# A change to a kernel

A Trainium2 kernel in Tile. Each change is traced through the code before it is run; then its result is given, and at the end why.

## The inputs

From the reference program:

~~~python
D_MODEL = 1024
BATCH = 1
SEQ = 256
DEPTH = 2
CHUNK = 64
Q_BLOCK = 128
HEAD_DIM = 64
N_HEADS_FOX = 6
N_HEADS_SB = 5
N_HEADS_DSA = 5
W_FOX = N_HEADS_FOX * HEAD_DIM
W_SB = N_HEADS_SB * HEAD_DIM
W_DSA = N_HEADS_DSA * HEAD_DIM
KV_LATENT = 128
N_IDX_HEADS = 4
IDX_DIM = 64
TOPK_MAX = 256
ROPE_THETA = 500000.0
ROPE_DIM = HEAD_DIM // 4
D_FF = 2816
N_BRANCH = 3
EPS = 1e-6
D_IN = 3 * W_FOX + N_HEADS_FOX + 3 * W_SB + W_DSA + KV_LATENT + N_IDX_HEADS * IDX_DIM + IDX_DIM + N_IDX_HEADS + N_BRANCH * D_MODEL
SWA_Q_HEADS = 8
SWA_KV_HEADS = 2
SWA_WINDOW = 128
MOBA_HEADS = 8
MOBA_BLOCK = 256
MOBA_TOPK = 3
MOBA_Q_CHUNK = 32
D_FF_2 = 4 * D_MODEL
ROPE_THETA_2 = 10000.0
NORM_EPS = 1e-6
NEG_INF = -1e30
SWA_Q_W = SWA_Q_HEADS * HEAD_DIM
SWA_KV_W = SWA_KV_HEADS * HEAD_DIM
MOBA_W = MOBA_HEADS * HEAD_DIM
IN_SPLITS = [SWA_Q_W, SWA_KV_W, SWA_KV_W, MOBA_W, MOBA_W, MOBA_W, D_MODEL, D_MODEL]
IN_W = int(sum(IN_SPLITS))
_drawn_inputs = setup_inputs
def setup_inputs(seed=0):
    out = dict(first_inputs(seed))
    for name, value in second_inputs(seed + 1).items():
        if name != "x":
            out[name + "_2"] = value
    return out
def setup_inputs(seed=0):
    import zlib
    import numpy as np
    out = dict(_drawn_inputs(seed))
    spreads = {}
    factors = {'g_kv_latent': 7.096,
     'g_idx_k': 3.031,
     'g_ffn2': 4.048,
     'g_final': 2.805,
     'rms_mix_2': 8.0,
     'q_norm_swa_2': 8.0,
     'k_norm_swa_2': 8.0,
     'q_norm_moba_2': 8.0,
     'k_norm_moba_2': 8.0,
     'swa_sinks_2': 8.0}
    for name, (base, spread) in spreads.items():
        noise = np.random.default_rng([zlib.crc32(name.encode()), seed]).standard_normal(out[name].shape)
        drawn = base * np.exp(spread * noise) if base else spread * noise
        out[name] = __import__('jax').numpy.asarray(drawn.astype(out[name].dtype))
    for name, factor in factors.items():
        out[name] = (out[name] * factor).astype(out[name].dtype)
    return out
~~~

## The kernel

This version passes the check below. Parts that the changes do not touch are left out, as marked.

~~~python
from contextlib import ExitStack
import concourse.bass as bass
import concourse.tile as tile
from concourse import mybir
from concourse._compat import with_exitstack
F32 = mybir.dt.float32
F32R = mybir.dt.float32r
BF16 = mybir.dt.bfloat16
I32 = mybir.dt.int32
AF = mybir.ActivationFunctionType
ALU = mybir.AluOpType
AX = mybir.AxisListType
PSUM = bass.MemoryType.PSUM
D = 1024
DFF = 2816
EPS = 1e-6
NEG = -1e30
BLOCKED = -3.0e38
TAKEN = -3.4e38
MAGIC = 12582912.0
NBUF = 8
NRAW = 4
NS4 = 14
NS2 = 18
LEAD = 6
SKEW_2 = 7
SKEW_1 = 6
JOB_GAP = 2
PREP_WAIT = 5
SEL_WAIT = 2
FIRST_GATES = 3
TAIL_SKEW = 3
LAST_CUTS = (0, 512, 768, 1024)
CHORE_PACE = (2, 3)
UP_WAIT = 2
ACT_WAIT = 3
P_WAIT = 4
MERGE_WAIT = 3
PT_WAIT = 3
ROPE_WAIT = 5
PI = 3.1415925
TWO_PI = (6.28125, 0.0019350051879882812, 3.0199159819567e-07)
COLS = {}
_n = 0
for _l in range(2):
    for _k in ("g_ffn1", "g_mix", "g_ffn2"):
        COLS[_k, _l] = _n
        _n += 8
    COLS["g_kv_latent", _l] = _n
    _n += 1
COLS["c_2"] = _n
_n += 8
COLS["is_scale"] = _n
_n += 1
NCOLS = _n
@with_exitstack
def tile_kernel(ctx: ExitStack, tc: tile.TileContext, a, out, stages=99):
    nc = tc.nc
    V, S, T, G = nc.vector, nc.scalar, nc.tensor, nc.gpsimd
    def pool(name, bufs, **kw):
        return ctx.enter_context(tc.tile_pool(name=name, bufs=bufs, **kw))
    const = pool("const", 1)
    rawp = pool("rawp", NRAW)
    hip = pool("hip", NBUF)
    lop = pool("lop", NBUF)
    s4p = pool("s4p", NS4)
    s2p = pool("s2p", NS2)
    small = pool("small", 6)
    mmp = pool("mmp", 3, space=PSUM)
    trp = pool("trp", 5, space=PSUM)
    dram = pool("dram", 1, space=bass.MemoryType.DRAM)
    ctx.enter_context(tc.manual_schedule())
    def slab4(shape, dt=F32):
        return s4p.tile(shape, dt, name="s4", tag="s4")
    def slab2(shape, dt=F32):
        return s2p.tile(shape, dt, name="s2", tag="s2")
    def bank():
        return trp.tile([128, 512], F32, name="tr")
    def row(name, l, n):
        ap = a[name]
        return bass.AP(tensor=ap.tensor, offset=ap.offset + l * ap.shape[-1], ap=[[0, 128], [1, n]])
    def bc(ap, shape):
        return ap.to_broadcast(shape)
    def tk(t):
        return slice(t * 128, (t + 1) * 128)
    x = [const.tile([128, D], F32, name=f"x{t}") for t in range(2)]
    ident = const.tile([128, 128], F32, name="ident")
    cols = const.tile([128, NCOLS], F32, name="cols")
    tri = const.tile([128, 512], F32, name="tri")
    nhalf = const.tile([128, 32], F32, name="nhalf")
    identb = const.tile([128, 128], BF16, name="identb")
    masks = const.tile([128, 5, 128], BF16, name="masks")
    trir = const.tile([128, 2, 128], F32R, name="trir")
    rope1 = const.tile([128, 2, 2, 16], F32, name="rope1")
    sin2 = const.tile([128, 2, 2, 32], F32, name="sin2")
    mods = [dram.tile([12, 512], F32, name=f"mods{l}") for l in range(2)]
    modd = [dram.tile([12, 512], F32, name=f"modd{l}") for l in range(2)]
    one = const.tile([128, 32], F32, name="one")
    csil = const.tile([128, 8], F32, name="csil")
    rowb = const.tile([128, 2, 96], F32, name="rowb")
    ZERO, CAUSAL, PREV, STRICT_T = 0, 1, 2, 4
    def gcol(name, l):
        c = COLS[name, l]
        return cols[:, c:c + 8]
    def setup_late():
        yield 10
        S.activation(csil, cols[:, COLS["c_2"]:COLS["c_2"] + 8], AF.Silu)
        spawn(chores())
        mk = slab2([128, 3, 128])
        pi = small.tile([128, 2], I32, name="pi")
        pf = small.tile([128, 2], F32, name="pf")
        inv = small.tile([128, 32], F32, name="inv")
        for dst, src in ((tri, a["tri"]), (mk, a["masks"]), (rope1, a["rope1"]), (pi, a["pos"]), (inv, bc(a["inv"][None, :], [128, 32]))):
            nc.sync.dma_start(out=dst, in_=src)
            yield 2
        for l in range(2):
            for c, n, nm in ((0, 6, "b_forget"), (8, 8, "swa_sinks_2"), (32, 64, "g_idx_k")):
                nc.sync.dma_start(out=rowb[:, l, c:c + n], in_=row(nm, l, n))
                yield 2
        yield 8
        V.memset(masks[:, 0], 0.0)
        V.tensor_copy(masks[:, 1:3], mk[:, 0:2])
        V.tensor_copy(masks[:, 3], mk[:, 0])
        V.tensor_copy(masks[:, 4], mk[:, 2])
        V.tensor_copy(trir, tri[:, 256:512].rearrange("p (a b) -> p a b", a=2))
        V.tensor_copy(identb, ident)
        for l in range(2):
            V.tensor_scalar(rowb[:, l, 16:24], rowb[:, l, 8:16], -1.0, None, op0=ALU.mult)
        V.tensor_copy(pf, pi)
        w = slab2([128, 3, 2, 32])
        ang, n, nh = w[:, 0], w[:, 1], w[:, 2]
        for t in range(2):
            V.tensor_scalar(ang[:, t], inv, pf[:, t:t + 1], None, op0=ALU.mult)
        for first in (True, False):
            V.tensor_scalar(n, ang, 0.15915494309189535, MAGIC, op0=ALU.mult, op1=ALU.add)
            V.tensor_scalar(n, n, -MAGIC, None, op0=ALU.add)
            if first:
                V.tensor_scalar(nh, n, 1.0 / 4096, MAGIC, op0=ALU.mult, op1=ALU.add)
                V.tensor_scalar(nh, nh, -MAGIC, 4096.0, op0=ALU.add, op1=ALU.mult)
                V.tensor_sub(n, n, nh)
            for c in TWO_PI:
                if first:
                    V.scalar_tensor_tensor(ang, nh, -c, ang, op0=ALU.mult, op1=ALU.add)
                V.scalar_tensor_tensor(ang, n, -c, ang, op0=ALU.mult, op1=ALU.add)
            yield 2
        V.tensor_scalar(nh, ang, 1.5707963267948966, None, op0=ALU.add)
        V.tensor_scalar(n, nh, PI, -6.283185307179586, op0=ALU.is_gt, op1=ALU.mult)
        V.tensor_add(nh, nh, n)
        V.tensor_scalar(nh, nh, PI, -PI, op0=ALU.min, op1=ALU.max)
        V.tensor_scalar(ang, ang, PI, -PI, op0=ALU.min, op1=ALU.max)
        S.activation(sin2[:, :, 0], nh, AF.Sin)
        S.activation(sin2[:, :, 1], ang, AF.Sin)
        spawn(launcher())
    chains = []
    jobs = []
    def spawn(gen):
        chains.append([0, gen])
    def step():
        for c in list(chains):
            if c[0] > 1:
                c[0] -= 1
                continue
            try:
                c[0] = next(c[1]) or 1
            except StopIteration:
                chains.remove(c)
    def launcher():
        while True:
            kind = next((k for k in jobs if k[0]()), None)
            while kind is not None and kind[2]:
                spawn(kind[2].pop(0)())
                yield kind[1]
            if kind is not None:
                jobs.remove(kind)
            yield 1
    def transposes(src, n=128):
        pt = trp.tile([128, 4, 128], F32, name="tr")
        for i, s in enumerate(src):
            T.transpose(pt[:n, i, :], s, ident)
        return pt
    def chunks(src, k):
        return [src[:, i * 128:(i + 1) * 128] for i in range(k)]
    class HT:
        def __init__(self, sizes=None):
            self.q, self.done = {}, set()
            self.at = [(i, j) for i, n in enumerate(sizes or [4] * 8) for j in range(n)]
        def tile(self, i):
            if i not in self.q:
                self.q[i] = (slab4([128, 4, 256], F32R), slab4([128, 4, 256], F32R))
            return self.q[i]
        def put(self, i, t, src, n=4):
            h, l = self.tile(i)
            S.activation(h[:, :n, tk(t)], src, AF.Copy)
            yield 1
            V.tensor_sub(l[:, :n, tk(t)], src, h[:, :n, tk(t)].bitcast(F32))
            self.done.add((i, t))
        def ready(self, kc, t):
            return (self.at[kc][0], t) in self.done
        def get(self, kc, t, p):
            i, j = self.at[kc]
            h, l = self.q[i]
            return h[:p, j, tk(t)], l[:p, j, tk(t)]
    class Block:
        def __init__(self, ap, K, n0, n, h, after, skew=0, second=None):
            self.ap, self.K, self.n0, self.n, self.h, self.after, self.skew = ap, K, n0, n, h, after, skew
            self.ps = {}
            self.cols = [(n0, 0, n)] if second is None else [(n0, 0, n // 2), (second, n // 2, n // 2)]
            self.rows = [min(128, K - k) for k in range(0, K, 128)]
    plan = []
    class Prep:
        def __init__(self, kind, A=None, sh=None, gB=None):
            self.kind, self.A, self.sh, self.gB = kind, A, sh, gB
            self.y = {}
            self.hT = HT()
            w = const.tile([128, 2, 8], F32, name=f"prep{len(preps)}")
            preps.append(self)
            self.ms = w
            self.r = [w[:, t, 4:5] for t in range(2)]
        def square(self, t, nh, o=0):
            S.activation(slab2([128, 512], BF16), x[t][:, nh * 512:(nh + 1) * 512], AF.Square, scale=1.0 / 32,
                         accum_out=self.ms[:, t, o + nh:o + nh + 1])
        def rsqrt(self, t):
            ms = self.ms[:, t]
            V.tensor_scalar(ms[:, 0:1], ms[:, 0:1], ms[:, 1:2], EPS, op0=ALU.add, op1=ALU.add)
            G.tensor_tensor(self.r[t], ms[:, 0:1], nhalf[:, 0:1], op=ALU.pow)
        def half(self, t, nh):
# ... lines 227 to 229 left out
            if self.kind == 1:
                if nh == 1:
                    self.rsqrt(t)
                yield 2 if nh else 6
                yield from self.put(t, nh, xs)
                return
# ... lines 236 to 243 left out
            if self.kind == "final":
# ... lines 245 to 248 left out
                rr = ms[:, 5:6]
            else:
                self.rsqrt(t)
            zs = []
# ... lines 253 to 261 left out
            if self.kind == "final":
                for i in range(2):
                    xs = x[t][:, i * 512:(i + 1) * 512]
                    V.tensor_scalar(xs, xs, self.r[t], None, op0=ALU.mult)
        def put(self, t, nh, src):
            pt = transposes(chunks(src, 4))
            yield 1
            tmp = slab2([128, 4, 128])
            V.tensor_tensor(tmp, pt, bc(self.A[:, nh * 4:nh * 4 + 4, None], [128, 4, 128]), op=ALU.mult)
            yield from self.hT.put(nh, t, tmp)
        def direct(self, t, nh, pt, js, first=0):
            h, l = self.hT.tile(nh)
            for j in js:
                S.activation(h[:, j, tk(t)], pt[:, j - first], AF.Copy, scale=self.A[:, nh * 4 + j:nh * 4 + j + 1])
            yield
            for j in js:
                V.scalar_tensor_tensor(l[:, j, tk(t)], pt[:, j - first], self.A[:, nh * 4 + j:nh * 4 + j + 1], h[:, j, tk(t)].bitcast(F32),
                                       op0=ALU.mult, op1=ALU.subtract)
            self.hT.done.add((nh, t))
    preps = []
    def chores():
        nxt = None
        for l in range(2):
            w = a["w_ada_2"][l].rearrange("(p k) n -> p k n", k=8)
            for s in range(12):
                for k in range(8):
                    raw, nxt = nxt, (slab2([128, 512]), k, l, s)
                    nc.sync.dma_start(out=nxt[0], in_=w[:, k, s * 512:(s + 1) * 512])
                    yield CHORE_PACE[k % len(CHORE_PACE)]
                    while busy:
                        yield 1
                    if raw is not None:
                        accumulate(*raw)
        yield 2
        accumulate(*nxt)
    accs = []
    def accumulate(raw, k, l, s):
        c = csil[:, k:k + 1]
        if k == 0:
            accs.append(slab2([128, 512]))
            V.tensor_scalar(accs[0], raw, c, None, op0=ALU.mult)
        else:
            V.scalar_tensor_tensor(accs[0], raw, c, accs[0], op0=ALU.mult, op1=ALU.add)
        if k == 7:
            spawn(reduce_slice(l, s, accs.pop()))
    def reduce_slice(l, s, acc):
        held.append(acc)
        if s % 4 < 3:
            return
# ... lines 311 to 313 left out
        ps = bank()
        for i in range(4):
            T.matmul(ps[32 * i:32 * i + 32], one, held[i], start=True, stop=True)
        held.clear()
        yield 1
        m = slab2([128, 512])
# ... lines 320 to 334 left out
        mod_done.add(l)
    held = []
    mod_done = set()
    busy = []
    def mod_row(dst, l, v):
        assert l in mod_done
        for h in range(2):
            g = slab2([128, 512])
            nc.sync.dma_start(out=g, in_=modd[l][v * 2 + h:v * 2 + h + 1, :].to_broadcast([128, 512]))
            dst.append(g)
    def plan_ffn(l, prep, w_gu, w_down, nxt, before_down=None):
        sizes = [4, 4, 4, 4, 4, 2]
        aT = HT(sizes)
        for j in range(6):
            n, c0 = sizes[j] * 128, sum(sizes[:j]) * 128
            sg = {}
            def silu(t, ps, n=n, sg=sg):
                sg[t] = slab2([128, 512])
                S.activation(sg[t][:, :n], ps[:, :n], AF.Silu, scale=prep.r[t])
                yield
            def mul(t, ps, n=n, sg=sg, j=j):
                act = slab2([128, 512])
                V.scalar_tensor_tensor(act[:, :n], ps[:, :n], prep.r[t], sg.pop(t)[:, :n], op0=ALU.mult, op1=ALU.mult)
                yield ACT_WAIT
                pt = transposes(chunks(act, n // 128))
                yield 1
                yield from aT.put(j, t, pt[:, :n // 128], n // 128)
            def both(t, ps, silu=silu, mul=mul):
                yield from silu(t, ps[:, 0:256])
                yield from mul(t, ps[:, 256:512])
            if n == 256:
                plan.append(Block(w_gu[l], D, c0, 512, prep.hT, both, second=DFF + c0))
            else:
                plan.append(Block(w_gu[l], D, c0, n, prep.hT, silu, skew=SKEW_1 * (j == 0)))
                plan.append(Block(w_gu[l], D, DFF + c0, n, prep.hT, mul))
        if before_down:
            before_down()
        for nh in range(2):
            def add(t, ps, nh=nh):
                xs = x[t][:, nh * 512:(nh + 1) * 512]
                V.scalar_tensor_tensor(xs, ps, 0.5, xs, op0=ALU.mult, op1=ALU.add)
                yield from nxt.half(t, nh)
            if nh and nxt.kind == "final":
                plan.append(lambda: busy.append(1))
            plan.append(Block(w_down[l], DFF, nh * 512, 512, aT, add))
    TS = ((0, 128), (128, 256))
    PLAIN = masks[:, CAUSAL], masks[:, ZERO:CAUSAL + 1].rearrange("p a b -> p (a b)")
    WINDOW = masks[:, CAUSAL], masks[:, PREV:PREV + 2].rearrange("p a b -> p (a b)")
    def softmax_heads(qk, mask, scales, deliver, sinks=None):
        sps = [bank() for _ in qk]
        for t, (c0, w) in enumerate(TS):
            for sp, (q, k_) in zip(sps, qk):
                T.matmul(sp[:, c0:c0 + w], q[:, tk(t)], k_[:, 0:w], start=True, stop=True)
        yield 1
        sts, Ps = [], []
        for i, sp in enumerate(sps):
            st = small.tile([128, 8], F32, name="st")
            mx, ngm = st[:, 0:2], st[:, 2:4]
            P = slab2([128, 384])
            for t, (c0, w) in enumerate(TS):
                V.tensor_tensor_reduce(P[:, c0:c0 + w], sp[:, c0:c0 + w], mask[t], 1.0, -3.0e38, op0=ALU.add, op1=ALU.max,
                                       accum_out=mx[:, t:t + 1])
            for t in range(2):
                sc = scales[i](t)[1]
                if sinks is None:
                    V.tensor_scalar(ngm[:, t:t + 1], mx[:, t:t + 1], sc, None, op0=ALU.mult)
                else:
                    V.tensor_scalar(ngm[:, t:t + 1], mx[:, t:t + 1], sc, sinks[i][1], op0=ALU.mult, op1=ALU.min)
            sts.append(st)
            Ps.append(P)
        yield 1
        for i, (st, P) in enumerate(zip(sts, Ps)):
            ngm, sm, es = st[:, 2:4], st[:, 4:6], st[:, 6:8]
            for t, (c0, w) in enumerate(TS):
                S.activation(P[:, c0:c0 + w], P[:, c0:c0 + w], AF.Exp, bias=ngm[:, t:t + 1], scale=scales[i](t)[0],
                             accum_out=sm[:, t:t + 1])
            if sinks is not None:
                S.activation(es, ngm, AF.Exp, bias=sinks[i][0])
        yield 1
        for st, P in zip(sts, Ps):
            mx, sm, es = st[:, 0:2], st[:, 4:6], st[:, 6:8]
            if sinks is not None:
                V.tensor_add(sm, sm, es)
            V.reciprocal(mx, sm)
            for t, (c0, w) in enumerate(TS):
                V.tensor_scalar(P[:, c0:c0 + w], P[:, c0:c0 + w], mx[:, t:t + 1], None, op0=ALU.mult)
        yield P_WAIT
        pts = [transposes(chunks(P, 3)) for P in Ps]
        yield 1
        PTs = []
        for pt in pts:
            PT = slab2([128, 384])
            S.activation(PT, pt[:, 0:3].rearrange("p a b -> p (a b)"), AF.Copy)
            PTs.append(PT)
        yield PT_WAIT
        for i, PT in enumerate(PTs):
            yield from deliver(i)(PT)
    EIGHTH = lambda t: (0.125, -0.125)
    def halves(n):
        return [slice(64 * e, 64 * e + 64) for e in range(n)]
    class Pairs(HT):
        def __init__(self, heads):
            super().__init__()
            self.n, self.held, self.got = heads, [], 0
        def ready(self, kc, t):
            return self.got == self.n
        def put_head(self, h, PT, v0, v1):
            self.held.append((PT, v0, v1))
            if h % 2 == 0 and h < self.n - 1:
                return
            held, self.held = self.held, []
            ps = bank()
            halves = [(ps[o:o + 64], *e) for o, e in zip((0, 64), held)]
            for p, PT, v0, v1 in halves:
                T.matmul(p[:, 0:256], v0, PT[:, 0:256], start=True, stop=False)
            for p, PT, v0, v1 in halves:
                T.matmul(p[:, 128:256], v1, PT[:, 256:384], start=False, stop=True)
            n = 64 * len(held)
            hi, lo = self.tile(0)
            if n < 128:
                for z in (hi, lo):
                    G.memset(z[n:128, h // 2].bitcast(F32), 0.0)
            yield 1
            S.activation(hi[:n, h // 2], ps[:n, 0:256], AF.Copy)
            yield 1
            V.tensor_sub(lo[:n, h // 2], ps[:n, 0:256], hi[:n, h // 2].bitcast(F32))
            self.got += len(held)
    def plan_mixer(l, prep, nxt):
        w = a["w_in"][l]
        hT, r = prep.hT, prep.r
        F = {}
        flags = set()
        def rope(v, t, heads):
            s = slab2([128, 2, 6, 16])
            z = v[:, :, 0:16]
            for cs in range(2):
                V.tensor_tensor(s[:, cs, :heads], z, bc(rope1[:, t, cs, None, :], [128, heads, 16]), op=ALU.mult)
            V.tensor_sub(v[:, :, 0:8], s[:, 0, :heads, 0:8], s[:, 1, :heads, 8:16])
            V.tensor_add(v[:, :, 8:16], s[:, 0, :heads, 8:16], s[:, 1, :heads, 0:8])
        def idx(t, ps):
            if t == 0:
                F["iT"] = slab4([128, 4, 256])
                F["wi"] = const.tile([128, 2, 8], F32, name=f"wi{l}")
                F["wkv"] = slab2([128, 128])
                nc.sync.dma_start(out=F["wkv"], in_=a["w_kv_up"][l])
            wi = F["wi"][:, t]
            iT = F["iT"]
            I = slab2([128, 512])
            S.activation(I[:, 0:448], ps[:, 0:448], AF.Copy, scale=r[t])
            S.activation(wi[:, 0:4], ps[:, 448:452], AF.Copy, scale=r[t])
            yield 1
            if t == 0:
                for u in range(2):
                    V.tensor_scalar(r8[u], r[u], 0.125, None, op0=ALU.mult)
            jk = slab2([128, 128])
            ms = wi[:, 4:6]
            V.scalar_tensor_tensor(jk, I[:, 0:128], 1.0 / 128, I[:, 0:128], op0=ALU.mult, op1=ALU.mult, accum_out=ms[:, 0:1])
            V.scalar_tensor_tensor(jk[:, :64], I[:, 384:448], 1.0 / 64, I[:, 384:448], op0=ALU.mult, op1=ALU.mult, accum_out=ms[:, 1:2])
            V.tensor_scalar(ms, ms, EPS, None, op0=ALU.add)
            G.tensor_tensor(wi[:, 6:8], ms, nhalf[:, 0:2], op=ALU.pow)
            yield 2
            V.scalar_tensor_tensor(I[:, 384:448], I[:, 384:448], wi[:, 7:8], rowb[:, l, 32:96], op0=ALU.mult, op1=ALU.mult)
            rope(I[:, 128:448].rearrange("p (h d) -> p h d", d=64), t, 5)
            V.tensor_copy(I[:, 448:512], I[:, 384:448])
            yield 2
            pt = transposes(chunks(I, 4))
            yield 1
            c = COLS["g_kv_latent", l]
            S.activation(iT[:, 3, tk(t)], pt[:, 0], AF.Copy, scale=cols[:, c:c + 1])
            S.activation(iT[:, 0:3, tk(t)], pt[:, 1:4], AF.Copy)
            flags.add(("idx", t))
            if t == 1:
                spawn(index_scores())
        def index_scores():
# ... lines 509 to 512 left out
            for i in range(6):
                if i in (0, 2):
                    sps[i], sps[i + 1] = bank(), bank()
                    for t, (c0, wd) in enumerate(TS):
                        for e, rows in enumerate(halves(2)):
                            T.matmul(sps[i + e][:, c0:c0 + wd], iT[rows, i // 2, tk(t)], iT[rows, 2, 0:wd], start=True, stop=True)
                if 1 <= i < 5:
                    rls[i - 1] = slab2([128, 384])
                    S.activation(rls[i - 1], sps.pop(i - 1)[:, 0:384], AF.Relu)
                if i >= 2:
                    rl = rls.pop(i - 2)
                    for t, (c0, wd) in enumerate(TS):
                        A, c = acc[:, c0:c0 + wd], F["wi"][:, t, i - 2:i - 1]
                        if i == 2:
                            V.tensor_scalar(A, rl[:, c0:c0 + wd], c, None, op0=ALU.mult)
                        else:
                            V.scalar_tensor_tensor(A, rl[:, c0:c0 + wd], c, A, op0=ALU.mult, op1=ALU.add)
                yield 1
            for t, (c0, wd) in enumerate(TS):
                V.memset(acc[0:64, c0 + wd - 64:c0 + wd], BLOCKED)
            for _ in range(8):
                for t, (c0, wd) in enumerate(TS):
                    m8 = small.tile([128, 8], F32, name="m8")
                    V.max(out=m8, in_=acc[:, c0:c0 + wd])
                    V.match_replace(out=acc[:, c0:c0 + wd], in_to_replace=m8, in_values=acc[:, c0:c0 + wd], imm_value=TAKEN)
                    yield 1
            F["sel"] = slab2([128, 384], BF16)
# ... lines 540 to 543 left out
        def qc(t, ps):
            Q = slab2([128, 512])
# ... lines 546 to 551 left out
            kv = bank()
            T.matmul(kv[:, 0:128], F["iT"][:, 3, tk(t)], F["wkv"], start=True, stop=True)
            yield 1
            rk = F["wi"][:, t, 6:7]
# ... lines 556 to 566 left out
        def dsa_pair(h0):
            sel, vc, qcT = F["sel"], F["vc"], F["qcT"]
            return softmax_heads([(qcT[o, h0 // 2], qcT[o, 3]) for o in halves(min(2, 5 - h0))], (sel[:, 0:128], sel[:, 128:384]),
                                 (EIGHTH, EIGHTH), lambda i: lambda PT: yc.put_head(h0 + i, PT, vc[:, 0], vc[:, 1]))
        yb = Pairs(5)
        r8 = [prep.ms[:, t, 6:7] for t in range(2)]
        def sb_side(name, scale):
            def f(t, ps):
                if t == 0:
                    F[name] = slab4([128, 4, 256])
                z = slab2([128, 320])
                S.activation(z, ps[:, :320], AF.Copy, scale=scale[t])
                yield 3
                pt = transposes(chunks(z, 2))
                T.transpose(pt[:64, 2], z[:, 256:320], ident)
                yield 1
                S.activation(F[name][:, 0:2, tk(t)], pt[:, 0:2], AF.Copy)
                S.activation(F[name][:64, 2, tk(t)], pt[:64, 2], AF.Copy)
                flags.add((name, t))
            return f
        def value(name, n):
            def f(t, ps):
                F[name, t] = slab2([128, 512])
                S.activation(F[name, t][:, :n], ps[:, :n], AF.Copy, scale=r[t])
                flags.add((name, t))
                yield
            return f
        def sb_pair(h0):
            n = min(2, 5 - h0)
            zs = [bank() for _ in range(n)]
            qk = [(F["qb"][o, h0 // 2], F["kb"][o, h0 // 2]) for o in halves(n)]
            for z, (q_, k_) in zip(zs, qk):
                T.matmul(z[:, 0:256], k_[:, 0:128], q_[:, 0:256], start=True, stop=False)
            for z, (q_, k_) in zip(zs, qk):
                T.matmul(z[:, 256:384], k_[:, 128:256], q_[:, 128:256], start=False, stop=False)
            for z in zs:
                T.matmul(z.rearrange("p (a b) -> p a b", a=2)[:, :, 0:128], identb, bc(masks[:, STRICT_T, None, :], [128, 2, 128]),
                         start=False, stop=True)
            yield 1
            es, parts_ = [], []
# ... lines 607 to 612 left out
            yield 2
            for z, e in zip(zs, es):
                hi, lo = slab2([128, 384], F32R), slab2([128, 384], F32R)
                V.scalar_tensor_tensor(e, z[:, 0:384], 0.0, e, op0=ALU.max, op1=ALU.add)
                S.activation(hi, e, AF.Copy)
                V.tensor_sub(lo, e, hi.bitcast(F32))
                parts_.append((hi, lo))
            yield 2
            for z, (hi, lo) in zip(zs, parts_):
                for p in (hi, lo):
                    T.matmul(z[:, 0:384], trir[:, 0], p, start=False, stop=False, skip_group_check=True)
                    T.matmul(z[:, 128:256], trir[:, 1], p[:, 256:384], start=False, stop=p is lo, skip_group_check=True)
            yield 1
            ats = []
# ... lines 627 to 630 left out
            yield 1
            for h, at in zip((h0, h0 + 1), ats):
                yield from yb.put_head(h, at, F["vb", 0][:, h * 64:(h + 1) * 64], F["vb", 1][:, h * 64:(h + 1) * 64])
        ya = Pairs(6)
        vf = value("va", 390)
        def va(t, ps):
# ... lines 637 to 640 left out
            f = small.tile([128, 2, 6], F32, name="f")
            fa = small.tile([128, 2, 6], F32, name="fa")
# ... lines 643 to 653 left out
            ps = bank()
            T.matmul(ps[:, 0:6], tri[:, 0:128], f[:, 0], start=True, stop=True)
            T.matmul(ps[:, 8:14], tri[:, 128:256], f[:, 0], start=True, stop=False)
            T.matmul(ps[:, 8:14], tri[:, 0:128], f[:, 1], start=False, stop=True)
            yield 2
            F["c8"] = small.tile([128, 2, 8], F32, name="c8")
# ... lines 660 to 696 left out
        def begin():
            busy.append(1)
            S.preload_act_table_set("natural_log_exp_and_others")
            jobs.append((lambda: "sel" in flags and have("qc")(), 2 * JOB_GAP, [lambda h=h: dsa_pair(h) for h in (0, 2, 4)]))
            jobs.append((have("qb", "kb", "vb"), 6, [lambda h=h: sb_pair(h) for h in (0, 2, 4)]))
            jobs.append((have("qa", "ka", "va"), 2 * JOB_GAP, [lambda h=h: fox_pair(h) for h in (0, 2, 4)]))
        plan.append(begin)
        plan.append(Block(w, D, 2438, 452, hT, idx, skew=SKEW_1))
# ... lines 705 to 711 left out
        def fox_pair(h0):
            return softmax_heads([(F["q" + e][:, h0 // 2], F["k" + e][:, h0 // 2]) for e in "eo"], PLAIN, (EIGHTH, EIGHTH),
                                 lambda i: lambda PT: ya.put_head(h0 + i, PT, *(F["va", u][:, (h0 + i) * 64:(h0 + i + 1) * 64] for u in range(2))))
        def have(*names):
            return lambda: all((n, t) in flags for n in names for t in range(2))
        gates, mT = {}, HT()
        def gate(i, nh):
            def f(t, ps):
                gates[i, nh, t] = slab2([128, 512])
                S.activation(gates[i, nh, t], ps, AF.Copy, scale=r[t])
                yield
            plan.append(Block(w, D, 2890 + i * D + nh * 512, 512, hT, f))
# ... lines 724 to 729 left out
            def add(t, ps, nh=nh):
                xs = x[t][:, nh * 512:(nh + 1) * 512]
                V.tensor_add(xs, ps, xs)
                yield from nxt.half(t, nh)
            plan.append(Block(a["w_out"][l], D, nh * 512, 512, mT, add))
        plan.append(busy.clear)
    def plan_merge(nh, branches, gates, mT):
        mg = {}
        def sigmoids():
            for b in branches:
                for t in range(2):
                    g = gates[b[3], nh, t]
                    S.activation(g, g, AF.Sigmoid)
                    yield 1
        plan.append(lambda: spawn(sigmoids()))
        for j, (y, wu, K, i) in enumerate(branches):
            def f(t, ps, i=i, j=j):
                g = gates.pop((i, nh, t))
                V.tensor_tensor(g, ps, g, op=ALU.mult)
                if j:
                    V.tensor_add(mg[t], mg[t], g)
                else:
                    mg[t] = g
                if j == len(branches) - 1:
                    yield MERGE_WAIT
                    pt = transposes(chunks(mg.pop(t), 4))
# ... lines 756 to 759 left out
    def plan_tables(l, F):
        NM = ("q_norm_swa_2", "k_norm_swa_2", "q_norm_moba_2", "k_norm_moba_2")
        def tables():
            F["tabs"] = slab4([128, 4, 2, 2, 2, 32])
            gs = slab2([128, 4, 64])
            for i, nm in enumerate(NM):
                nc.sync.dma_start(out=gs[:, i], in_=row(nm, l, 64))
            yield 16
            for i in range(4):
                for t in range(2):
                    for cs in range(2):
                        V.tensor_tensor(F["tabs"][:, i, t, cs], gs[:, i].rearrange("p (a b) -> p a b", a=2),
                                        bc(sin2[:, t, cs, None, :], [128, 2, 32]), op=ALU.mult)
                yield 2
        plan.append(lambda: spawn(tables()))
    def plan_mix2(l, prep, nxt, F, before_out):
        w = a["w_in_2"][l]
        hT = prep.hT
        flags = set()
        def moments(src, heads, dst):
            n = heads * 64
            sq = slab2([128, 512])
            S.activation(sq[:, :n], src, AF.Square, scale=0.125)
            yield 1
            V.tensor_reduce(dst, sq[:, :n].rearrange("p (h d) -> p h d", d=64), axis=AX.X, op=ALU.add)
            V.tensor_scalar(dst, dst, EPS, None, op0=ALU.add)
            G.tensor_tensor(dst, dst, nhalf[:, :heads], op=ALU.pow)
        def rotated(src, heads, t, i, dst):
            s1, s2 = slab2([128, 8, 2, 32]), slab2([128, 8, 2, 32])
            for cs, o in ((0, s1), (1, s2)):
                tab = F["tabs"][:, i, t, cs].rearrange("p a b -> p (a b)")
                V.tensor_tensor(o[:, :heads].rearrange("p h a b -> p h (a b)"), src,
                                bc(tab[:, None, :], [128, heads, 64]), op=ALU.mult)
            V.tensor_sub(dst[:, :, 0], s1[:, :heads, 0], s2[:, :heads, 1])
            V.tensor_add(dst[:, :, 1], s1[:, :heads, 1], s2[:, :heads, 0])
        def q_side(name, i):
            def f(t, ps):
                if t == 0:
                    F[name] = slab4([128, 4, 256])
                    F[name, "r"] = const.tile([128, 2, 2, 8], F32, name=f"{name}r{l}")
# ... lines 800 to 813 left out
        def normed(src, heads, t, i, y):
            rr = small.tile([128, 8], F32, name="rr")
            xn = slab2([128, 8, 64])
            z = xn[:, :heads].rearrange("p h d -> p (h d)")
            S.activation(z, src, AF.Copy)
            yield from moments(z, heads, rr[:, :heads])
            yield 2
            V.tensor_tensor(xn[:, :heads], xn[:, :heads], bc(rr[:, :heads, None], [128, heads, 64]), op=ALU.mult)
            rotated(xn[:, :heads], heads, t, i, y)
        def ka(t, ps):
# ... lines 824 to 828 left out
            yield from normed(ps[:, 0:128], 2, t, 1, y[:, 0:2])
            V.tensor_copy(y[:, 4:6], bc(y[:, 0:1], [128, 2, 2, 32]))
            V.tensor_copy(y[:, 6:8], bc(y[:, 1:2], [128, 2, 2, 32]))
            yield ROPE_WAIT
            pt = transposes(chunks(y[:, 4:8].rearrange("p h a b -> p (h a b)"), 2))
# ... lines 834 to 836 left out
        def kb(t, ps):
            if t == 0:
                F["kb"] = slab4([128, 4, 256])
            y = slab2([128, 8, 2, 32])
            yield from normed(ps, 8, t, 3, y)
            yield ROPE_WAIT
            pt = transposes(chunks(y.rearrange("p h a b -> p (h a b)"), 4))
            yield 1
            S.activation(F["kb"][:, :, tk(t)], pt, AF.Copy)
            flags.add(("kb", t))
        def vb(t, ps):
            F["vb", t] = slab2([128, 512])
            S.activation(F["vb", t], ps, AF.Copy)
            flags.add(("vb", t))
            yield
        ya, yb = Pairs(8), Pairs(8)
        def scales(name, h):
            return lambda t: (F[name, "r"][:, t, 0, h:h + 1], F[name, "r"][:, t, 1, h:h + 1])
        def swa_pair(h0):
            g = h0 // 4
            return softmax_heads([(F["qa"][o, h0 // 2], F["ka"][o, g]) for o in halves(2)], WINDOW,
                                 [scales("qa", h0 + i) for i in range(2)],
                                 lambda i: lambda PT: ya.put_head(h0 + i, PT, *(F["va"][:, u, g * 64:g * 64 + 64] for u in range(2))),
                                 [(rowb[:, l, 8 + h:9 + h], rowb[:, l, 16 + h:17 + h]) for h in (h0, h0 + 1)])
        def moba_pair(h0):
            return softmax_heads([(F["qb"][o, h0 // 2], F["kb"][o, h0 // 2]) for o in halves(2)], PLAIN,
                                 [scales("qb", h0 + i) for i in range(2)],
                                 lambda i: lambda PT: yb.put_head(h0 + i, PT, *(F["vb", u][:, (h0 + i) * 64:(h0 + i + 1) * 64] for u in range(2))))
        def have(*names):
            return lambda: all((n, t) in flags for n in names for t in range(2))
# ... lines 867 to 870 left out
        def gate(i, nh):
            def f(t, ps):
                gates[i, nh, t] = slab2([128, 512])
                S.activation(gates[i, nh, t], ps, AF.Copy)
                yield
            plan.append(Block(w, D, 2304 + i * D + nh * 512, 512, hT, f))
# ... lines 877 to 892 left out
    def plan_res(w, K, hT, gt, nxt, cuts=(0, 512, 1024)):
        for c, e in zip(cuts, cuts[1:]):
            def add(t, ps, c=c, e=e):
                xs = x[t][:, c:e]
                tmp = slab2([128, 512])[:, :e - c]
                V.tensor_tensor(tmp, ps[:, :e - c], gt[c // 512][:, c % 512:c % 512 + e - c], op=ALU.mult)
                V.tensor_add(xs, xs, tmp)
                if nxt == "out":
                    nc.sync.dma_start(out=out[0, tk(t), c:e], in_=xs)
                elif nxt:
                    yield from nxt(t, c // 512)
                yield
            if e == 1024 and nxt:
                plan.append(lambda: busy.append(1))
            plan.append(Block(w, K, c, e - c, hT, add))
    def plan_mlp2(l, prep, gt, nxt, before_down=None, cuts=(0, 512, 1024)):
        for part in range(2):
            uT = HT()
            for j in range(4):
                def up(t, ps, j=j, uT=uT):
                    u = slab2([128, 512])
                    S.activation(u, ps, AF.Relu)
                    S.activation(u, u, AF.Square)
                    yield UP_WAIT
                    pt = transposes(chunks(u, 4))
                    yield 1
                    yield from uT.put(j, t, pt)
                plan.append(Block(a["w_up_2"][l], D, part * 2048 + j * 512, 512, prep.hT, up, skew=SKEW_2 * (part == 0 and j == 0)))
            if part and before_down:
                before_down()
            plan_res(a["w_down_2"][l][part * 2048:(part + 1) * 2048], 2048, uT, gt, nxt if part else None, cuts if part else (0, 512, 1024))
    F2 = [{}, {}]
    p_ffn = [Prep(1, gcol("g_ffn1", 0))]
    p = p_ffn[0]
    for l in range(2):
# ... lines 928 to 933 left out
        gB = []
        q = Prep(1, gcol("g_ffn1", 1)) if l == 0 else Prep("final", [], [], gB=gB)
        if l == 1:
            def load_gB():
                for h in range(2):
                    g = slab2([128, 512])
                    ap = a["g_final"]
                    nc.sync.dma_start(out=g, in_=bass.AP(tensor=ap.tensor, offset=ap.offset + h * 512, ap=[[0, 128], [1, 512]]))
                    gB.append(g)
            plan.append(load_gB)
        plan_ffn(l, p, a["w_ffn2_gu"], a["w_ffn2_down"], q, (lambda q=q: (plan_tables(0, F2[0]), plan.append(lambda: (mod_row(q.A, 0, 1), mod_row(q.sh, 0, 0))))) if l else None)
        plan.append("stage")
        p = q
    for l in range(2):
# ... lines 948 to 950 left out
        plan.append("stage")
        p = Prep(2, [], []) if l == 0 else None
        plan_mlp2(l, q, gt, "out" if p is None else (lambda t, nh, p=p: p.half(t, nh)), (lambda p=p: (plan_tables(1, F2[1]), plan.append(lambda: (mod_row(p.A, 1, 1), mod_row(p.sh, 1, 0))))) if l == 0 else None,
                  LAST_CUTS if l else (0, 512, 1024))
        plan.append("stage")
    if stages < 99:
        cut = [i for i, b in enumerate(plan) if b == "stage"][stages - 1]
        del plan[cut:]
    hooks = {}
    blocks = []
    for b in plan:
        if isinstance(b, Block):
            blocks.append(b)
        elif b != "stage":
            hooks.setdefault(len(blocks), []).append(b)
    pieces, groups = [], []
    for bi, b in enumerate(blocks):
        nk = len(b.rows)
        for g0 in range(0, nk, 4):
            gr = range(g0, min(nk, g0 + 4))
            groups.append((b, gr))
            for k0 in range(g0, gr.stop, 2):
                pieces.append((bi, len(groups) - 1, range(k0, min(gr.stop, k0 + 2))))
    units = []
    order = list(range(len(pieces)))
    lag = {}
    for bi, b in enumerate(blocks):
        if b.skew and bi:
            s = min(i for i, p in enumerate(pieces) if p[0] == bi)
            lag[s - b.skew] = lag[s] = b.skew
    lag[len(pieces) - TAIL_SKEW] = TAIL_SKEW
    lag[0] = 2
    i = 0
    while i < len(pieces):
        n = lag.get(i, 1)
        units += [(i + j, 0) for j in range(n)] + [(i + j, 1) for j in range(n)]
        i += n
    raws, parts = {}, {}
    def emit_dma(gi, q=nc.sync, cuts=None):
        b, gr = groups[gi]
        if gi not in raws:
            raws[gi] = rawp.tile([128, 4, 512], F32, name="raw")
        raw = raws[gi]
        k0 = gr.start
        full = len([k for k in gr if b.rows[k] == 128])
        cuts = cuts or (0, full)
        for c, o, n in b.cols:
            for i, e in zip(cuts, cuts[1:]):
                if e > i:
                    q.dma_start(out=raw[:, i:e, o:o + n],
# ... lines 1001 to 1004 left out
    def emit_split(pi, lo_part, only=None):
        bi, gi, ks = pieces[pi]
        b = blocks[bi]
        if not lo_part and not only:
            parts[pi] = (hip.tile([128, 2, 512], F32R, name="whi"), lop.tile([128, 2, 512], F32R, name="wlo"))
        hi, lo = parts[pi]
        o = ks.start - groups[gi][1].start
        m = len(ks)
        if pi and b.rows[ks[-1]] == 128:
            todo = [(128, slice(0, m), slice(o, o + m))]
        else:
            todo = [(b.rows[k], i, o + i) for i, k in enumerate(ks)]
        for pr, d, e in todo if only is None else todo[only:only + 1]:
            h, src = hi[:pr, d, :b.n], raws[gi][:pr, e, :b.n]
            if pr < 128:
                G.memset((lo if lo_part else hi)[pr:128, d, :b.n].bitcast(F32), 0.0)
            if lo_part:
                V.tensor_sub(lo[:pr, d, :b.n], src, h.bitcast(F32))
            else:
                S.activation(h, src, AF.Copy)
    def split_step(upto):
        nonlocal nh_, nl
        if nl < nh_:
            emit_split(nl, True)
            nl += 1
        if nh_ <= upto:
            emit_split(nh_, False)
            nh_ += 1
    nh_ = nl = freed = 0
    nd = 0
    def loads():
        nonlocal nd
        while nd < len(groups) and nd <= pieces[min(nl, len(pieces) - 1)][1] + NRAW - 1:
            emit_dma(nd)
            nd += 1
    def load_x(t, h):
        nc.sync.dma_start(out=x[t][:, h * 512:(h + 1) * 512], in_=a["x"][0, tk(t), h * 512:(h + 1) * 512])
    def first(t, h, wait):
        yield wait
        pt = transposes(chunks(x[t][:, h * 512:(h + 1) * 512], 4))
        for _ in p0.direct(t, h, pt, range(4)):
            pass
        yield 1
        p0.square(t, h)
        if h:
            p0.rsqrt(t)
    def square_first():
        yield 1
        p0.square(0, 0)
    def warm(n):
        ps = bank()
        for _ in range(n):
            T.matmul(ps, dummy[:, 0:128], dummy, start=True, stop=True)
    p0 = p_ffn[0]
    nc.sync.dma_start(out=ident, in_=a["ident"])
# ... lines 1060 to 1077 left out
    pt1 = transposes(chunks(x[0][:, 256:512], 2))
    emit_split(0, False, 0)
    half0 = p0.direct(0, 0, pt0, range(2))
    next(half0)
    emit_split(0, True, 0)
    emit_split(0, False, 1)
    for _ in half0:
        pass
    emit_split(0, True, 1)
    half0 = p0.direct(0, 0, pt1, range(2, 4), 2)
    next(half0)
    emit_split(1, False)
    for _ in half0:
        pass
    emit_split(1, True)
    nh_ = nl = 2
    spawn(square_first())
# ... lines 1095 to 1097 left out
    for ui, (pi, t) in enumerate(units):
        bi, gi, ks = pieces[pi]
        b = blocks[bi]
        for hk in hooks.pop(bi, []):
            hk()
        loads()
        for wait in range(400):
            step()
            if all(b.h.ready(k, t) for k in ks):
                break
        else:
            raise RuntimeError(f"block {bi} never ready")
        while nl <= pi:
            split_step(pi)
        if t not in b.ps:
            b.ps[t] = mmp.tile([128, 512], F32, name="mm")
        ps = b.ps[t][:, :b.n]
        hi, lo = parts[pi]
        for i, k in enumerate(ks):
            xh, xl = b.h.get(k, t, 128)
            T.matmul(ps, xh, hi[:, i, :b.n], start=(k == 0), stop=False)
            T.matmul(ps, xh, lo[:, i, :b.n], start=False, stop=False)
            T.matmul(ps, xl, hi[:, i, :b.n], start=False, stop=(k == len(b.rows) - 1))
        if ks.stop == len(b.rows):
            spawn(b.after(t, b.ps.pop(t)))
        if t == 1:
            parts.pop(pi)
            freed += 1
        split_step(min(pi + LEAD, freed + NBUF - 1, len(pieces) - 1))
    for _ in range(60):
        step()
# ... lines 1129 to 1131 left out
_NATURAL = ["x", "w_ffn1_gu", "w_ffn1_down", "w_in", "b_forget", "w_kv_up", "g_idx_k", "w_up_fox", "w_up_sb", "w_up_dsa",
            "w_out", "w_ffn2_gu", "w_ffn2_down", "g_final", "w_ada_2", "b_ada_2", "rms_mix_2", "rms_mlp_2", "w_in_2", "q_norm_swa_2", "k_norm_swa_2",
            "q_norm_moba_2", "k_norm_moba_2", "swa_sinks_2", "w_o_swa_2", "w_o_moba_2", "w_out_2", "w_up_2", "w_down_2"]
def host_arrays(inputs):
# ... lines 1136 to 1145 left out
    arr["cols"] = cols
    arr["pos"] = np.ascontiguousarray(np.asarray(inputs["positions_2"]).reshape(2, 128).T)
    i = np.arange(128)
    arr["ident"] = np.eye(128, dtype=f32)
    le = (i[:, None] <= i[None, :]).astype(f32)
    arr["tri"] = np.concatenate([le, np.ones((128, 128), f32), -(i[:, None] >= i[None, :]).astype(f32),
                                 -np.ones((128, 128), f32)], axis=1)
    m = np.zeros((128, 3, 128), f32)
    m[:, 0][i[None, :] > i[:, None]] = NEG
    m[:, 1][i[None, :] <= i[:, None]] = NEG
    m[:, 2][i[:, None] >= i[None, :]] = NEG
    arr["masks"] = m
    inv1 = f32(500000.0) ** (-np.arange(0, 16, 2, dtype=f32) / f32(16))
    ang = np.arange(256, dtype=f32)[:, None] * inv1[None, :]
    cs = np.stack([np.cos(ang), np.sin(ang)], axis=1).astype(f32)
    cs = np.concatenate([cs, cs], axis=-1)
    arr["rope1"] = np.ascontiguousarray(cs.reshape(2, 128, 2, 16).transpose(1, 0, 2, 3))
    arr["inv"] = (f32(10000.0) ** (-np.arange(32, dtype=f32) / f32(32))).astype(f32)
    return arr
def kernel(**inputs):
# ... lines 1166 to 1169 left out
    for name, v in host_arrays(inputs).items():
        arrays[f"in_{name}_dram"] = v
        aps[name] = nc.dram_tensor(f"in_{name}_dram", v.shape, mybir.dt.from_np(v.dtype), kind="ExternalInput").ap()
    out = nc.dram_tensor("out_0_dram", (1, 256, D), F32, kind="ExternalOutput").ap()
# ... lines 1174 to 1178 left out
~~~

## The check

Each version is built for the chip and then run in the instruction-level simulator with its race detector on. The run must end, and the outputs must be finite and agree with the reference within bounds. A version can fail by a data race, a semaphore race, a deadlock, NaN or inf, wrong values, a read of memory that it has not written, or a refusal by the build. The simulator fills memory that was never written with NaN and refuses most reads of bytes that still belong to an earlier tile. Tile gives a tile its slot at its first write; tiles of one tag take their slots in the order in which the code first writes them, while other ready work may be reordered; a deadlock over slots is found when the kernel is built. The race detector takes semaphore waits and drains, with what follows from them, as order. Queue order serves between TensorE's matmuls and transposes, except in the row-tile case below; on another engine it does not order a compute instruction's write after an earlier compute instruction's read, whatever the distance. It also counts as data races, when nothing orders them, two engines on one PSUM bank and 32-partition quadrant, reads included; two matmuls from different row tiles of one tiling mode into one bank and quadrant; and two Pool instructions in which different Q7 cores both read or both write the same 16 partitions, the cores being counted from each operand's start partition. A wait on an engine's compute instruction covers its earlier compute instructions. Most reads of SBUF or PSUM bytes last written under another tensor's name are refused, padding included.

## Change 1, to the kernel above

~~~diff
--- before.py
+++ after.py
@@ -86,7 +86,7 @@
     x = [const.tile([128, D], F32, name=f"x{t}") for t in range(2)]
     ident = const.tile([128, 128], F32, name="ident")
     cols = const.tile([128, NCOLS], F32, name="cols")
-    tri = const.tile([128, 512], F32, name="tri")
+    tri = const.tile([128, 256], F32, name="tri")
     nhalf = const.tile([128, 32], F32, name="nhalf")
     identb = const.tile([128, 128], BF16, name="identb")
     masks = const.tile([128, 5, 128], BF16, name="masks")
@@ -107,10 +107,11 @@
         S.activation(csil, cols[:, COLS["c_2"]:COLS["c_2"] + 8], AF.Silu)
         spawn(chores())
         mk = slab2([128, 3, 128])
-        pi = small.tile([128, 2], I32, name="pi")
-        pf = small.tile([128, 2], F32, name="pf")
-        inv = small.tile([128, 32], F32, name="inv")
-        for dst, src in ((tri, a["tri"]), (mk, a["masks"]), (rope1, a["rope1"]), (pi, a["pos"]), (inv, bc(a["inv"][None, :], [128, 32]))):
+        pi = slab2([128, 2], I32)
+        late = slab2([128, 2, 128])
+        pfi = slab2([128, 34])
+        pf, inv = pfi[:, 0:2], pfi[:, 2:34]
+        for dst, src in ((tri, a["tri"][:, 0:256]), (late, a["tri"][:, 256:512].rearrange("p (a b) -> p a b", a=2)), (mk, a["masks"]), (rope1, a["rope1"]), (pi, a["pos"]), (inv, bc(a["inv"][None, :], [128, 32]))):
             nc.sync.dma_start(out=dst, in_=src)
             yield 2
         for l in range(2):
@@ -122,7 +123,7 @@
         V.tensor_copy(masks[:, 1:3], mk[:, 0:2])
         V.tensor_copy(masks[:, 3], mk[:, 0])
         V.tensor_copy(masks[:, 4], mk[:, 2])
-        V.tensor_copy(trir, tri[:, 256:512].rearrange("p (a b) -> p a b", a=2))
+        V.tensor_copy(trir, late)
         V.tensor_copy(identb, ident)
         for l in range(2):
             V.tensor_scalar(rowb[:, l, 16:24], rowb[:, l, 8:16], -1.0, None, op0=ALU.mult)
@@ -440,24 +441,29 @@
             return self.got == self.n
         def put_head(self, h, PT, v0, v1):
             self.held.append((PT, v0, v1))
-            if h % 2 == 0 and h < self.n - 1:
+            if h % 4 < 3 and h < self.n - 1:
                 return
             held, self.held = self.held, []
+            c, m = (h + 1 - len(held)) // 2, len(held)
             ps = bank()
-            halves = [(ps[o:o + 64], *e) for o, e in zip((0, 64), held)]
-            for p, PT, v0, v1 in halves:
-                T.matmul(p[:, 0:256], v0, PT[:, 0:256], start=True, stop=False)
-            for p, PT, v0, v1 in halves:
-                T.matmul(p[:, 128:256], v1, PT[:, 256:384], start=False, stop=True)
-            n = 64 * len(held)
+            spots = [(slice(64 * (i % 2), 64 * (i % 2) + 64), 256 * (i // 2), *z) for i, z in enumerate(held)]
+            for two in (spots[:2], spots[2:]):
+                for o, f, PT, v0, v1 in two:
+                    T.matmul(ps[o, f:f + 256], v0, PT[:, 0:256], start=True, stop=False)
+                for o, f, PT, v0, v1 in two:
+                    T.matmul(ps[o, f + 128:f + 256], v1, PT[:, 256:384], start=False, stop=True)
+            yield 1
             hi, lo = self.tile(0)
-            if n < 128:
+            todo = [(128, c, c + m // 2, ps[:, 0:256 * (m // 2)])] if m > 1 else []
+            if m % 2:
+                todo.append((64, c + m // 2, c + m // 2 + 1, ps[0:64, 256 * (m // 2):256 * (m // 2) + 256]))
                 for z in (hi, lo):
-                    G.memset(z[n:128, h // 2].bitcast(F32), 0.0)
-            yield 1
-            S.activation(hi[:n, h // 2], ps[:n, 0:256], AF.Copy)
-            yield 1
-            V.tensor_sub(lo[:n, h // 2], ps[:n, 0:256], hi[:n, h // 2].bitcast(F32))
+                    G.memset(z[64:128, c + m // 2].bitcast(F32), 0.0)
+            for n, c0, c1, src in todo:
+                S.activation(hi[:n, c0:c1], src.rearrange("p (a b) -> p a b", b=256), AF.Copy)
+            yield 1
+            for n, c0, c1, src in todo:
+                V.tensor_sub(lo[:n, c0:c1], src.rearrange("p (a b) -> p a b", b=256), hi[:n, c0:c1].bitcast(F32))
             self.got += len(held)
     def plan_mixer(l, prep, nxt):
         w = a["w_in"][l]
~~~

### Trace

1. Hunks in order.
 - `tri` shrinks from [128,512] to [128,256] in `const`.
 - `setup_late`: `pi`, `late` and `pfi` now come from tag `s2` (18 slots of 2 KiB). The names `pi`, `pf` and `inv` leave `small`. `pf` and `inv` are slices of `pfi`. One more DMA and one more `yield 2` appear.
 - `trir` is copied from `late`.
 - `put_head`: up to four heads share one bank of tag `tr`. Columns are `f` = 0 or 256. The memset moves, and the copies and subtractions span up to two chunks of `hi`/`lo`. PT tiles (tag `s2`) stay in `held` longer.

2. Who writes the bytes of `tri`, `late` and `trir`? `tri` gets `a["tri"][:, 0:256]`. The printed reads are `tri[:, 0:128]` and `tri[:, 128:256]`, both inside it. `late` is [128,2,128], and its DRAM source is columns 256:512 split with a=2, the same 256 elements in the same order. `V.tensor_copy(trir, late)` has equal shapes and still rounds to F32R. Omitted lines of `sb_pair`, `reduce_slice` and others might name `tri`; the printed sb matmuls use `trir`.

3. `pfi` is [128,34]. The DMA writes `inv` = 2:34, and `V.tensor_copy(pf, pi)` writes 0:2. The reads are `inv` and `pf[:, t:t+1]`, so all 34 columns are written before use. `pi` is a whole [128,2] I32 DMA. An integer to fp32 copy is legal on VectorE, and positions below 2^24 are exact. The DMA does not cast.

4. Does one more `yield 2` make anything late? Setup takes about 60 steps before `spawn(launcher())`. FFN1 alone has 11 blocks over K=1024, 4 pieces each and two units per piece: 88 units before its down projection. The mixer comes after that, so its masks and `trir` are written earlier in program order.

5. Head grouping for n=5.
 - h=0,1,2: `h % 4 < 3` and h<4, so return.
 - h=3: flush with m=4, c=(4-4)//2=0.
 - h=4: 4<4 is false, so flush with m=1, c=(5-1)//2=2.
 For n=6, h=3 flushes c=0; h=4 returns; h=5 flushes m=2, c=(6-2)//2=2. For n=8, h=3 gives c=0 and h=7 gives m=4, c=2. The old index h//2 held heads (0,1),(2,3),(4,5),(6,7) in chunks 0..3. The new indices agree.

6. Shapes. For m=4, `ps[:, 0:512]` becomes [128,2,256] against `hi[:128, 0:2]`. For m=2, `ps[:, 0:256]` becomes [128,1,256] against `hi[:, 2:3]`. For m=1, the only entry is (64,2,3,`ps[0:64, 0:256]`), and the memset covers 64:128 of chunk 2. `spots[2:]` is then empty. Pool writes SBUF only. Each `tensor_sub` has one PSUM input, fp32. `lo` chunks get the same coverage as `hi`.

7. Can heads reach `held` out of order? A pair's generator has fixed delays, and the mixer pairs of one kind start 4 or 6 steps apart in the order 0,2,4. `put_head` now returns without yielding for h=0,1,2, so heads 0,1 are appended in one step and 2,3 in a later step. `held` is swapped before any yield, so pair 4 cannot mix in. The job lists of `plan_mix2` are left out. `got` sums 4+1, 4+2 or 4+4, and `ready` stays false until the last flush has emitted its `lo`.

8. Accumulation bits. The first pair: start on quadrants 0-1 at columns 0:256, start on quadrants 2-3, then accumulate at 128:256 in each. The bits there are set by the same partition half's start, so the values add. The second pair starts at 256:512, which clears the whole bank's bits in those quadrants. The Trainium skill's PSUM page says `first_mm` clears bits and leaves data. The first pair is already complete, so nothing later adds to it. The second pair's accumulate at 384:512 finds its own bits set.

9. Is the group check upset? Each half ends with `stop=True` before the next start in its quadrants. The passing `sb_pair` opens at 0:256 and continues at 256:384 without skipping the check, so a group may be continued outside the columns of its start. Two starts in one bank also occur in `softmax_heads`.

10. Tile positions. K is 128 for all these matmuls, hence one row tile. The halves are column tiles 0 and 64, on disjoint quadrants. ScalarE reads the bank after the matmuls; VectorE needs `hi`, so it comes after ScalarE. No two engines touch the bank unordered.

11. Slots of `s2`. PT tiles of heads 0,1 are now released by the matmuls emitted at head 3: 4 steps later for the softmax kinds, 6 for sb. Could S or V stop on a full pool with PT0 held, ahead of the write of PT2 or PT3? Other long-lived tiles include `va` x2, `vb` x2, `sel`, possibly `vc`, and the gates, each nh holding 3x2=6. These alone are about 12, plus two held tiles, plus working ones. A softmax pair adds 2 P, and its PT follows the transposes that free P. An sb pair adds es x2 and hi/lo x4, up to 6 briefly, then ats x2. The sum can approach or touch 18 if gates overlap the sb pairs.

12. A full pool is a wait unless every holder depends on the blocked engine. Held PTs do depend on later S or V writes, so the margin shrinks by two. Whether gates are planned before the sb pairs finish rests on omitted lines 705-711 and 724-729, so no cycle is established. The three setup slabs (`pi`, `late`, `pfi`) live only in the FFN phase, and none waits on another slab2 generator.

13. `ps` banks of tag `tr`: fewer are taken in total, one per four heads, each held from the matmuls to `tensor_sub`. `const` and `small` shrink, so space falls.

14. Weighing: arithmetic, indices, bits and orders all close. The riskiest new access is the second `start=True` in a bank that still holds the first pair's result; it is closed by `stop=True` on the first pair and by the clear affecting bits only. The remaining danger is a slot cycle on `s2` from held PTs, possible but not shown. The forecast is that it passes, with deadlock as the main alternative.

Verdict before the run: it passes the check (chance of passing: 60 in 100).

### Result

The version passed the check.

## Why change 1 passed

A near version deadlocked:

~~~text
DeadlockException: Deadlock detected!
Tile s2_8410 (needed by I-8411, InstActivation from kernel.py::428) is waiting for a slot of tag 's2' (without tag= or offset=, a tile's tag is its name) of pool 's2p' (bufs=18); all of that tag's slots are held by s2_6277, s2_6518, s2_6734, s2_6918, s2_6962, s2_6964, s2_7414, s2_7428, s2_8122, s2_8139, s2_8244, s2_8262, s2_8332, s2_8334, s2_8352, s2_8358, s2_8397, s2_8408.
Tile raw_8464 (needed by I-8465, InstDMACopy from kernel.py::1005) is waiting for a slot of tag 'raw' (without tag= or offset=, a tile's tag is its name) of pool 'rawp' (bufs=4); all of that tag's slots are held by raw_8181, raw_8254, raw_8330, raw_8406.
[cut]
~~~

From that version to this one:

~~~diff
--- before.py
+++ after.py
@@ -448,8 +448,9 @@
             ps = bank()
             spots = [(slice(64 * (i % 2), 64 * (i % 2) + 64), 256 * (i // 2), *z) for i, z in enumerate(held)]
-            for o, f, PT, v0, v1 in spots:
-                T.matmul(ps[o, f:f + 256], v0, PT[:, 0:256], start=True, stop=False)
-            for o, f, PT, v0, v1 in spots:
-                T.matmul(ps[o, f + 128:f + 256], v1, PT[:, 256:384], start=False, stop=True)
+            for two in (spots[:2], spots[2:]):
+                for o, f, PT, v0, v1 in two:
+                    T.matmul(ps[o, f:f + 256], v0, PT[:, 0:256], start=True, stop=False)
+                for o, f, PT, v0, v1 in two:
+                    T.matmul(ps[o, f + 128:f + 256], v1, PT[:, 256:384], start=False, stop=True)
             yield 1
             hi, lo = self.tile(0)
~~~

The weak place is the flush in `put_head` at the fourth head, where four PT tiles of tag `s2` are held.

The loop `for two in (spots[:2], spots[2:])` emits every matmul on the first two PTs before any on the last two. TensorE can therefore finish and release the first two while ScalarE still waits for a slot to write a later PT.

The near version emitted all four `start=True` matmuls first. The accumulating matmul that frees the first PT then stood behind the one reading the fourth PT.

Its message fits. I-8411 at line 428 counts back to `S.activation(PT, ...)`, and s2_8410 finds all 18 slots held. Likely s2_8408 and s2_8410 are the two PTs of one pair, with the two held PTs among the other holders. The `raw` wait then likely follows from the stall. The message does not name the cycle. The rule, from the check and the message, is that a slot is taken at first write, and a cycle over slots stops the build.

The same order keeps the sums right by the PSUM skill page: a second `start=True` clears the bank's bits in its quadrants, so the near version's later accumulate on the first pair would overwrite. Not run, as the build stopped first.

On a chip. No chip run of this version is shown, and a pass in the simulator leaves that open.

The trace in hindsight. Step 8 decided the accumulation risk: the first pair is complete before the second start. The slot risk was seen in steps 11 and 12 but never closed.

Step 4 is false: "about 60 steps". The yields sum to 10+12+12+8+4 = 46; its 88 units recount correctly.

Step 12, "Held PTs do depend on later S or V writes", misses what decides: the first two PTs' own matmuls now precede every matmul that reads the last two, so their release does not need the last PT written.

Steps 2, 7, 11 and 12 leaned on left-out lines, and step 9 guessed at the group check. The pass settles for the build and simulator the `s2` cycle, the group check and any unseen `tri` reader. No second fault was named.

To carry over. When a change holds several tiles of one tag for a joint flush, check that the instructions releasing the earliest tiles stand on their engine's queue ahead of any that need the last tile written. When the groups share a PSUM bank and quadrants, also check that each group is complete before the next `start=True`.
